# A change to a kernel

A Trainium2 kernel in raw Bass. Each change is traced through the code before it is run; then its result is given, and at the end why.

## The inputs

From the reference program:

~~~python
D_MODEL = 1024
BATCH = 1
SEQ = 256
DEPTH = 2
DEC_BATCH = 1
DEC_SEQ = 256
PAST_LEN = 128
RET_HEADS = 4
RET_HEAD_DIM = 128
RET_WIDTH = RET_HEADS * RET_HEAD_DIM
DIFF_HEADS = 4
DIFF_HEAD_DIM = 64
DIFF_V_DIM = 2 * DIFF_HEAD_DIM
DIFF_WIDTH = DIFF_HEADS * DIFF_V_DIM
MIX_WIDTH = RET_WIDTH + DIFF_WIDTH
IN_COLS = 4 * RET_WIDTH + 3 * DIFF_WIDTH
D_FF = 2816
CHUNK = 128
Q_BLOCK = 128
REL_BUCKETS = 32
REL_MAX_DIST = 128
ROPE_BASE = 10000.0
EPS = 1e-6
kernel_name = "hybrid_retention_diffattn_macaron_encoder"
_drawn_inputs = setup_inputs
def setup_inputs(seed: int = 0) -> dict:
    key = jax.random.key(seed)
    ks = jax.random.split(key, 24)
    f32 = jnp.float32
    nrm = lambda k, s, sc: jax.random.normal(k, s, f32) * sc
    gain = lambda k, s: 1.0 + 0.02 * jax.random.normal(k, s, f32)
    gamma = 1.0 - 2.0 ** (-5.0 - np.arange(RET_HEADS, dtype=np.float32))
    base_logit = jnp.asarray(np.log(gamma / (1.0 - gamma)), f32)
    decay_logit = jnp.broadcast_to(base_logit, (DEPTH, 2, RET_HEADS)) + 0.01 * jax.random.normal(ks[8], (DEPTH, 2, RET_HEADS), f32)
    return {
        "x_prompt": jax.random.normal(ks[0], (BATCH, SEQ, D_MODEL), f32),
        "x_sample": jax.random.normal(ks[1], (DEC_BATCH, DEC_SEQ, D_MODEL), f32),
        "ffn1_norm": gain(ks[2], (DEPTH, D_MODEL)),
        "ffn1_wg": nrm(ks[3], (DEPTH, D_MODEL, D_FF), D_MODEL ** -0.5),
        "ffn1_wu": nrm(ks[4], (DEPTH, D_MODEL, D_FF), D_MODEL ** -0.5),
        "ffn1_wd": nrm(ks[5], (DEPTH, D_FF, D_MODEL), D_FF ** -0.5),
        "mix_norm": gain(ks[6], (DEPTH, D_MODEL)),
        "w_in": nrm(ks[7], (DEPTH, D_MODEL, IN_COLS), D_MODEL ** -0.5),
        "ret_decay_logit": decay_logit,
        "ret_gn_g": gain(ks[9], (DEPTH, RET_WIDTH)),
        "diff_qn_g": gain(ks[10], (DEPTH, 2, DIFF_HEAD_DIM)),
        "diff_kn_g": gain(ks[11], (DEPTH, 2, DIFF_HEAD_DIM)),
        "diff_lambda": nrm(ks[12], (DEPTH, 4, DIFF_HEAD_DIM), 0.1),
        "diff_subln_g": gain(ks[13], (DEPTH, DIFF_V_DIM)),
        "rel_bias_table": nrm(ks[14], (REL_BUCKETS, DIFF_HEADS), 0.1),
        "w_out": nrm(ks[15], (DEPTH, MIX_WIDTH, D_MODEL), MIX_WIDTH ** -0.5),
        "ffn2_norm": gain(ks[16], (DEPTH, D_MODEL)),
        "ffn2_wg": nrm(ks[17], (DEPTH, D_MODEL, D_FF), D_MODEL ** -0.5),
        "ffn2_wu": nrm(ks[18], (DEPTH, D_MODEL, D_FF), D_MODEL ** -0.5),
        "ffn2_wd": nrm(ks[19], (DEPTH, D_FF, D_MODEL), D_FF ** -0.5),
        "final_norm": gain(ks[20], (DEPTH, D_MODEL)),
    }
def setup_inputs(seed=0):
    import zlib
    import numpy as np
    out = dict(_drawn_inputs(seed))
    spreads = {}
    factors = {'ffn1_norm': 3.123,
     'ret_gn_g': 5.029,
     'diff_qn_g': 4.049,
     'diff_kn_g': 4.202,
     'diff_subln_g': 3.411,
     'ffn2_norm': 5.377}
    for name, (base, spread) in spreads.items():
        noise = np.random.default_rng([zlib.crc32(name.encode()), seed]).standard_normal(out[name].shape)
        drawn = base * np.exp(spread * noise) if base else spread * noise
        out[name] = __import__('jax').numpy.asarray(drawn.astype(out[name].dtype))
    for name, factor in factors.items():
        out[name] = (out[name] * factor).astype(out[name].dtype)
    return out
~~~

## The kernel

This version passes the check below. Parts that the changes do not touch are left out, as marked.

~~~python
import math
from contextlib import ExitStack
import numpy as np
import concourse.bass as bass
from concourse import mybir
F32 = mybir.dt.float32
F32R = mybir.dt.float32r
ALU = mybir.AluOpType
ACT = mybir.ActivationFunctionType
AX = mybir.AxisListType
P = 128
DEPTH = 2
SEQ = 256
BATCHES = 2
T = SEQ * BATCHES
D_MODEL = 1024
KD = D_MODEL // P
# ... lines 18 to 20 left out
HEADS = 4
QT = SEQ // P
EPS = 1e-6
WIN = SEQ + P
LINE = 512
HALF = P // 2
assert sum(CHUNKS) == NF
UT = 8
SLOTS = 4
RAW = 2
AHEAD = SLOTS
FFN_UNITS = 2 * NF + KD * len(CHUNKS)
PROJ_TILES = 28
UNITS = 2 * FFN_UNITS + PROJ_TILES + KD
U_ATT = FFN_UNITS
U_OUT = U_ATT + PROJ_TILES
# ... lines 37 to 52 stand in the diff
def at_step(when, count, t):
    return next((n for n in range(count) if when(n) == t), None)
TURNS = []
PAIRS = []
for _t in range(STEPS):
    if (_n := at_step(turn_at, N_ITEMS, _t)) is not None:
        TURNS.append(("a", _n))
    if 1 <= _t <= PROJ_TILES and TILES[_t - 1][0] in ("dv", "rv"):
        TURNS.append(TILES[_t - 1])
# ... lines 62 to 65 left out
PAR = {}
# ... lines 67 to 69 left out
    PAR[_name] = slice(_at, _at + _n)
    _at += _n
N_PAR = _at
# ... lines 73 to 76 left out
def build(nc, x, w_gu, w_dn, w_p, w_o, par, lam_vec, table, one_hot, cossin, rel, ident_in, centre_in, y):
    with ExitStack() as ctx:
        def sb(name, shape, dt=F32):
            return ctx.enter_context(nc.sbuf_tensor(name, shape, dt))
# ... lines 81 to 85 left out
        hg_hi = sb("hg_hi", [P, KD, T], F32R)
        hg_lo = sb("hg_lo", [P, KD, T], F32R)
        a_hi = sb("a_hi", [P, UT, T], F32R)
        a_lo = sb("a_lo", [P, UT, T], F32R)
        raw = sb("raw", [P, RAW, UT * P])
        w_hi = sb("w_hi", [P, SLOTS, UT, P], F32R)
        w_lo = sb("w_lo", [P, SLOTS, UT, P], F32R)
        s1 = sb("s1", [P, 2, T])
        s2 = sb("s2", [P, 2, T])
        s3 = sb("s3", [P, 2, T])
        s4 = sb("s4", [P, 2, T])
        acc = sb("acc", [P, T])
        sq = sb("sq", [P, 2, T])
        rms = sb("rms", [P, T])
        dkq = sb("dkq", [P, 2, 2, T])
        rkq = sb("rkq", [P, 2, 2, T])
        v = sb("v", [P, T // P, HEADS, P])
        rg = sb("rg", [P, HEADS, T])
# ... lines 104 to 110 stand in the diff
        ident = sb("ident", [P, P])
        centre = sb("centre", [P, P])
        ones = sb("ones", [P, P])
        blocks = sb("blocks", [P, P])
        pr = sb("pr", [P, N_PAR])
# ... lines 116 to 128 stand in the diff
        banks += [pair[:, 0, :], pair[:, 1, :]] + [bank(f"bank{i}", [P, T]) for i in range(4, 8)]
        banks = [b[:, :] if i not in (2, 3) else b for i, b in enumerate(banks)]
        gate_up = [(banks[0], banks[1]), (banks[2], banks[3])]
        down = [banks[4], banks[5]]
        proj = [banks[0], banks[1]]
        out_banks = [banks[0], banks[1], banks[4], banks[5]]
        turned, o_diff, stat, o_ret = banks[4], banks[5], banks[6], banks[7]
        line_dram = nc.dram_tensor("bias_lines", (HEADS, P, LINE), F32, kind="Internal").ap()
        per_layer = {}
        def signal(name, count):
            handle = sem(name)
            per_layer[id(handle)] = count
            return handle
        def at(signal_, l, n):
            count = per_layer[id(signal_)]
            return l * count + n if count else n
# ... lines 145 to 150 stand in the diff
        bias_in = signal("bias_in", 0)
        consts = signal("consts", 0)
        lines_done = signal("lines_done", 0)
        lines_ready = signal("lines_ready", 0)
# ... lines 155 to 178 left out
        proj_free = signal("proj_free", PROJ_TILES)
# ... lines 180 to 183 left out
        turn_done = signal("turn_done", len(TURNS))
        turn_free = signal("turn_free", len(TURNS))
        pair_done = signal("pair_done", len(PAIRS))
        pair_free = signal("pair_free", len(PAIRS))
        max_ready = signal("max_ready", N_ITEMS)
# ... lines 189 to 193 left out
        sub_rms = signal("sub_rms", HEADS)
# ... lines 195 to 204 left out
        dve_step = signal("dve_step", DVE_STEPS)
# ... lines 206 to 220 left out
        def stat_index(which, i=0):
            order = [("mix", 0)]
            for t in range(STEPS):
                if 1 <= t <= PROJ_TILES and TILES[t - 1][0] in ("dk", "dq"):
                    order.append(("qk", 2 * TILES[t - 1][1] + (TILES[t - 1][0] == "dq")))
                if (hd := at_step(subln_at, HEADS, t)) is not None:
                    order.append(("sub", hd))
                if (hd := at_step(ret_var_at, HEADS, t)) is not None:
                    order.append(("ret", hd))
            order += [("ffn2", 0), ("final", 0)]
            assert len(order) == STATS
            return order.index((which, i))
# ... lines 233 to 241 stand in the diff
            def load_ffn(l, f, u0):
                for c, (n, u, j) in enumerate(chunk_at):
                    with sp.Fori(0, n // 2) as i:
                        for s in range(4):
                            load(l, u0 + u + 4 * i + s, s,
                                 w_gu[l * (4 * NF) + (2 * NF * f + 2 * j) + 4 * i + s], UT)
                    if f == 0 and c == 0:
                        sp.wait_ge(up_ready, at(up_ready, l, 1))
                        sp.dma_start(pr[:, :], par[l]).then_inc(par_in, 16)
                        sp.dma_start(cs[:, :, :], cossin).then_inc(par_in, 16)
                        sp.dma_start(a_t[:, 0, :].rearrange("p (a b) -> p a b", a=1), lam_vec[l]).then_inc(par_in, 16)
                        sp.dma_start(o_d[:, 0:WIN], rel[0]).then_inc(par_in, 16)
                        sp.dma_start(o_r[:, 0:WIN], rel[1]).then_inc(par_in, 16)
                        with sp.If(l < 1):
                            sp.wait_ge(lines_ready, at(lines_ready, 0, 1))
                            out = bass.AP(lines.tensor, lines.offset, [list(lines.ap[0]), [0, P], [1, LINE]])
                            sp.dma_start(line_dram, out).then_inc(bias_in, 16)
                            sp.wait_ge(bias_in, at(bias_in, 0, 16))
                            skew = bass.AP(line_dram.tensor, line_dram.offset + P - 1,
                                           [[LINE - 1, P], [P * LINE, HEADS], [1, WIN]])
                            sp.dma_start(bias[:, :, :], skew).then_inc(bias_in, 16)
# ... lines 263 to 266 left out
            with sp.Fori(0, DEPTH) as l:
                load_ffn(l, 0, 0)
                with sp.Fori(0, PROJ_TILES // 4) as i:
                    for s in range(4):
                        load(l, U_ATT + 4 * i + s, s, w_p[l * PROJ_TILES + 4 * i + s], UT)
                with sp.Fori(0, KD // 4) as i:
                    for s in range(4):
                        load(l, U_OUT + 4 * i + s, s, w_o[l * KD + 4 * i + s], UT)
                load_ffn(l, 1, U_FFN2)
            for k in range(KD):
                sp.wait_ge(h_ready, at(h_ready, DEPTH - 1, H_UPDATES + k + 1))
                sp.dma_start(y[:, k, :], h[:, k, :]).then_inc(out_dma, 16)
# ... lines 279 to 287 stand in the diff
            pool.memset(rms[:, :], 1.0).then_inc(consts, 1)
# ... lines 289 to 298 stand in the diff
                pool.tensor_tensor(w_lo[:, s, 0:tiles, :].rearrange("p a b -> p (a b)"), raw[:, s % RAW, 0:n],
                                   w_hi[:, s, 0:tiles, :].rearrange("p a b -> p (a b)").bitcast(F32),
                                   ALU.subtract).then_inc(lo_done, 1)
            def lo_run(l, u, units, tiles):
# ... lines 303 to 305 left out
            with pool.Fori(0, DEPTH) as l:
                for u0 in (0, U_FFN2):
                    for n, u, _ in chunk_at:
                        lo_run(l, u0 + u, 2 * n, UT)
                        lo_run(l, u0 + u + 2 * n, KD, n)
                    if u0 == 0:
                        lo_run(l, U_ATT, PROJ_TILES + KD, UT)
        @block.tensor
        def _(pe):
            def three(out, w, m_hi, m_lo, first, last):
                s, k = w
# ... lines 317 to 322 stand in the diff
                        before(k)
                    last = three(out, (s, k), m_hi[:, k, :], m_lo[:, k, :], k == 0, k == tiles - 1)
                return last
            def statistic(l, weights, source, index):
                if index:
                    pe.wait_ge(stat_free, at(stat_free, l, index))
                pe.matmul(stat, weights[:, :], source, start=True, stop=True).then_inc(stat_done, 1)
            def ffn(l, f, u0):
# ... lines 331 to 333 left out
                def hg_tile(k):
                    pe.wait_ge(hg_ready, at(hg_ready, l, n0 * KD + k + 1))
                for c, (n, u, j) in enumerate(chunk_at):
                    def gate_and_up(i, first):
                        for b in range(2):
# ... lines 339 to 357 stand in the diff
                    if c == 0:
                        gate_and_up(0, True)
                        start = 1
                    with pe.Fori(start, n // 2) as i:
                        gate_and_up(i, False)
                    with pe.Fori(0, KD // 4) as i:
                        for s in range(4):
                            pe.wait_ge(lo_done, at(lo_done, l, u0 + u + 2 * n + 4 * i + s + 1 + RAW))
                            pe.wait_ge(h_ready, at(h_ready, l, KD + (first_out + c) * KD + 4 * i + s - 1))
                            pe.wait_ge(a_ready, at(a_ready, l, j0 + j + n - 1))
                            def before(k):
                                if k == n - 1:
                                    pe.wait_ge(a_ready, at(a_ready, l, j0 + j + n))
# ... lines 371 to 376 stand in the diff
                        pe.wait_ge(lo_done, at(lo_done, l, U_ATT + t + 1 + RAW))
                        if t >= 2:
                            pe.wait_ge(proj_free, at(proj_free, l, t - 1))
                        before = (lambda k: pe.wait_ge(hg_ready, at(hg_ready, l, KD + k + 1))) if t == 0 else None
                        last = product(proj[t % 2], s, hg_hi, hg_lo, KD, before)
                        last.then_inc(proj_done, 1)
                    if t == 0:
                        pe.wait_ge(acc_done, at(acc_done, l, KD))
                        statistic(l, ones, acc[:, :], stat_index("mix"))
                    kind, hd = TILES[t - 1] if 1 <= t <= PROJ_TILES else (None, 0)
                    if kind in ("dk", "dq"):
                        i = 2 * hd + (kind == "dq")
                        pe.wait_ge(qk_sq, at(qk_sq, l, i + 1))
                        statistic(l, blocks, sq[:, i % 2, :], stat_index("qk", i))
                    if (n := at_step(turn_at, N_ITEMS, t)) is not None:
                        pe.wait_ge(soft_ready, at(soft_ready, l, n + 1))
                        use = TURNS.index(("a", n))
                        if use:
                            pe.wait_ge(turn_free, at(turn_free, l, use))
                        for kt in range(QT):
# ... lines 397 to 403 stand in the diff
                        pe.wait_ge(turn_free, at(turn_free, l, TURNS.index(("a", n)) + 1))
                        if b == 0 and hd_n:
                            pe.wait_ge(o_d_ready, at(o_d_ready, l, hd_n))
                        for kt in range(QT):
# ... lines 408 to 426 stand in the diff
                        pe.wait_ge(qk_ready, at(qk_ready, l, 2 * hd_n + 2))
                        if use:
                            pe.wait_ge(pair_free, at(pair_free, l, use))
                        k_, q_ = dkq[:, hd_n % 2, 0, :], dkq[:, hd_n % 2, 1, :]
                        for half in range(2):
                            rows = slice(half * HALF, (half + 1) * HALF)
                            for j in range(QT):
                                q0 = b * SEQ + (QT - 1 - j) * P
# ... lines 435 to 440 stand in the diff
                        k_, q_ = rkq[:, hd_n % 2, 0, :], rkq[:, hd_n % 2, 1, :]
                        for b in range(2):
                            for j in range(QT):
                                k0 = b * SEQ + (QT - 1 - j) * P
                                last = pe.matmul(pair[:, b, j * SEQ:(j + 1) * SEQ], k_[:, k0:k0 + P],
                                                 q_[:, b * SEQ:(b + 1) * SEQ], start=True, stop=True)
                        last.then_inc(pair_done, 1)
                    if (hd_n := at_step(subln_at, HEADS, t)) is not None:
# ... lines 449 to 453 left out
                    if (hd_n := at_step(ret_mixv_at, HEADS, t)) is not None:
                        pe.wait_ge(pair_free, at(pair_free, l, PAIRS.index(("r", hd_n)) + 1))
                        pe.wait_ge(turn_free, at(turn_free, l, TURNS.index(("rv", hd_n)) + 1))
                        if hd_n:
                            pe.wait_ge(o_ret_free, at(o_ret_free, l, hd_n))
                        for b in range(2):
                            for j in range(QT):
                                last = pe.matmul(o_ret[:, b * SEQ:(b + 1) * SEQ], v[:, b * QT + QT - 1 - j, hd_n, :],
                                                 s4[:, b, j * SEQ:(j + 1) * SEQ], start=j == 0, stop=j == QT - 1)
                        last.then_inc(ret_mixv, 1)
# ... lines 464 to 469 left out
            def out_part(l, outs, ks):
                for o in outs:
                    if ks[0] == 0:
                        pe.wait_ge(lo_done, at(lo_done, l, U_OUT + o + 1 + RAW))
                        if o < 2:
                            pe.wait_ge(proj_free, at(proj_free, l, PROJ_TILES - 1 + o))
                        elif o == 2:
                            pe.wait_ge(turn_free, at(turn_free, l, len(TURNS)))
                        else:
                            pe.wait_ge(o_d_ready, at(o_d_ready, l, HEADS))
                    for k in ks:
                        if o == outs[0]:
                            pe.wait_ge(mix_ready, at(mix_ready, l, k + 1))
                        last = three(out_banks[o], (o, k), a_hi[:, k, :], a_lo[:, k, :], k == 0, k == KD - 1)
                    if ks[-1] == KD - 1:
                        last.then_inc(out_done, 1)
# ... lines 486 to 502 stand in the diff
            with pe.Fori(0, DEPTH) as l:
                ffn(l, 0, 0)
                attention(l)
# ... lines 506 to 508 left out
                statistic(l, ones, acc[:, :], stat_index("final"))
        @block.scalar
        def _(act):
            def split(l, s, tiles, nth, done=None):
                act.wait_ge(raw_in[s % RAW], at(raw_in[s % RAW], l, 16 * (nth + 1)))
                if done:
                    act.wait_ge(done[0], at(done[0], l, done[1]))
                act.activation(w_hi[:, s, 0:tiles, :].rearrange("p a b -> p (a b)"), raw[:, s % RAW, 0:tiles * P],
                               ACT.Copy).then_inc(hi_done, 1)
# ... lines 518 to 535 left out
            def factor(l, index, out, scale, done):
                act.wait_ge(stat_done, at(stat_done, l, index + 1))
                ins = act.activation(out, stat, ACT.Ln, bias=eps[:, 0:1], scale=scale)
                ins.then_inc(stat_free, 1)
                act.wait_ge(stat_free, at(stat_free, l, index + 1))
                act.activation(out, out, ACT.Exp, scale=-0.5).then_inc(done, 1)
# ... lines 542 to 559 left out
            def ffn(l, f, u0):
                j0 = f * NF
                for c, (n, u, j) in enumerate(chunk_at):
# ... lines 563 to 580 left out
                    last = n // 2 - 1
# ... lines 582 to 595 left out
            def layer_functions(l, part):
                if part == 0:
                    act.wait_ge(log_exp, at(log_exp, l, 1))
                    act.activation(lg[:, 2, :], lg[:, 1, :], ACT.Exp, scale=-1.0).then_inc(log_done, 1)
                    act.wait_ge(log_exp, at(log_exp, l, 2))
                    act.activation(lam[:, 0:2], lam[:, 0:2], ACT.Exp).then_inc(log_done, 1)
                elif part == 2:
                    for i in range(HEADS):
                        act.wait_ge(decay_arg, at(decay_arg, l, i + 1))
                        act.activation(decay[:, i, :], decay[:, i, :], ACT.Exp).then_inc(decay_exp, 1)
            def attention(l):
                factor(l, stat_index("mix"), rms[:, :], 1.0, rms_ready)
                for t in range(STEPS):
                    kind, hd = TILES[t] if t < PROJ_TILES else (None, 0)
                    if t < PROJ_TILES:
                        ahead(l, U_ATT + t)
                    if kind == "rg":
                        act.wait_ge(proj_free, at(proj_free, l, t + 1))
                        act.activation(rg[:, hd, :], rg[:, hd, :], ACT.Silu).then_inc(rg_ready, 1)
                        if hd == HEADS - 1:
                            act.preload_act_table_set("natural_log_exp_and_others")
                    if kind in ("dk", "dq"):
                        i = 2 * hd + (kind == "dq")
                        act.wait_ge(proj_free, at(proj_free, l, t + 1))
                        act.activation(sq[:, i % 2, :], dkq[:, hd % 2, i % 2, :], ACT.Square).then_inc(qk_sq, 1)
                    kind, hd = TILES[t - 1] if 1 <= t <= PROJ_TILES else (None, 0)
# ... lines 622 to 624 left out
                    if (n := at_step(turn_at, N_ITEMS, t)) is not None:
                        use = TURNS.index(("a", n))
                        act.wait_ge(turn_done, at(turn_done, l, use + 1))
                        if n:
                            act.wait_ge(mixv_done, at(mixv_done, l, n))
                        act.activation(flat(a_t[:, :, :]), turned, ACT.Copy).then_inc(turn_free, 1)
                    if kind in ("dv", "rv"):
                        use = TURNS.index((kind, hd))
                        act.wait_ge(turn_done, at(turn_done, l, use + 1))
                        act.activation(v[:, :, hd, :], turned.rearrange("p (a b) -> p a b", b=P), ACT.Copy)\
                            .then_inc(turn_free, 1)
# ... lines 636 to 648 stand in the diff
                        if hd_n:
                            act.wait_ge(mix_ready, at(mix_ready, l, MIX_ORDER.index(("d", hd_n - 1)) + 1))
                        act.activation(s3[:, 1, :], o_diff, ACT.Square).then_inc(o_d_sq, 1)
                        act.activation(o_d[:, :], o_diff, ACT.Copy).then_inc(o_d_ready, 1)
# ... lines 653 to 671 stand in the diff
            act.wait_ge(consts, at(consts, 0, 6))
            with act.Fori(0, DEPTH) as l:
                ffn(l, 0, 0)
                attention(l)
                for k in range(KD):
                    if k < 4:
                        ahead(l, U_OUT + k)
# ... lines 679 to 684 left out
        def _(dve):
# ... lines 686 to 696 left out
            def add_square(l, norm, k):
                dve.wait_ge(sq_done, at(sq_done, l, norm * KD + k + 1))
                if k == 0:
                    dve.tensor_copy(acc[:, :], sq[:, 0, :]).then_inc(acc_done, 1)
                else:
                    dve.wait_ge(acc_done, at(acc_done, l, norm * KD + k))
                    dve.tensor_tensor(acc[:, :], acc[:, :], sq[:, k % 2, :], ALU.add).then_inc(acc_done, 1)
            def add_next_square(l, start, k):
                dve.wait_ge(sq_next_done, at(sq_next_done, l, start + k + 1))
                if k == 0:
                    dve.tensor_copy(acc_next[:, :], sq_next[0]).then_inc(acc_next_done, 1)
# ... lines 708 to 755 left out
            def layer_functions(l, part):
# ... lines 757 to 775 left out
                elif part == 1:
# ... lines 777 to 787 left out
                    for odd in (13, 11, 9, 7, 5, 3):
                        dve.scalar_tensor_tensor(out=q_, in0=q_, scalar=1.0 / odd, in1=p_, op0=ALU.add, op1=ALU.mult).then_inc(dve_step, 1)
                        dve.wait_ge(dve_step, next_step(l))
                    dve.scalar_tensor_tensor(out=t_, in0=q_, scalar=1.0, in1=s_, op0=ALU.add, op1=ALU.mult).then_inc(dve_step, 1)
# ... lines 792 to 797 left out
                elif part == 2:
                    for i in range(HEADS):
                        dve.tensor_scalar(decay[:, i, :], o_r[:, 0:WIN], log_gamma[:, HEADS + i:HEADS + i + 1], None,
                                          ALU.mult).then_inc(dve_step, 1)
                        dve.wait_ge(dve_step, next_step(l))
                        dve.scalar_tensor_tensor(out=decay[:, i, :], in0=o_d[:, 0:WIN], scalar=log_gamma[:, i:i + 1],
                                                 in1=decay[:, i, :], op0=ALU.mult, op1=ALU.add).then_inc(decay_arg, 1)
                else:
                    for i in range(HEADS):
                        dve.wait_ge(decay_exp, at(decay_exp, l, i + 1))
                        dve.tensor_scalar(decay[:, i, :], decay[:, i, :], float(P) ** -0.5, None, ALU.mult).then_inc(dve_step, 1)
# ... lines 809 to 813 left out
            def mixed(l, which, source):
                k = MIX_ORDER.index(which)
                dve.tensor_copy(a_hi[:, k, :], source).then_inc(dve_step, 1)
                dve.wait_ge(dve_step, next_step(l))
                dve.tensor_tensor(a_lo[:, k, :], source, a_hi[:, k, :].bitcast(F32), ALU.subtract)\
                    .then_inc(mix_ready, 1)
            def attention(l):
                dve.wait_ge(rms_ready, at(rms_ready, l, 2))
                dve.wait_ge(bias_in, at(bias_in, 0, 32))
# ... lines 823 to 841 stand in the diff
                    if t == 1:
                        for i in range(2):
                            dve.tensor_tensor(cs[:, i, :], cs[:, i, :], rms[:, :], ALU.mult).then_inc(dve_step, 1)
                            dve.wait_ge(dve_step, next_step(l))
                    kind, hd = TILES[t - 1] if 1 <= t <= PROJ_TILES else (None, 0)
                    if kind in ("dk", "dq"):
                        i = 2 * hd + (kind == "dq")
                        dve.wait_ge(qk_rms, at(qk_rms, l, i + 1))
                        row = dkq[:, hd % 2, i % 2, :]
                        dve.scalar_tensor_tensor(out=row, in0=row, scalar=Q_GAIN if i % 2 else par_at("kn_g"),
                                                 in1=s2[:, i % 2, :], op0=ALU.mult, op1=ALU.mult).then_inc(qk_ready, 1)
# ... lines 853 to 863 stand in the diff
                                                pair[:, :, :].rearrange("p a (j k) -> p a j k", j=QT),
                                                windows2(decay, hd_n), ALU.mult)
# ... lines 866 to 872 stand in the diff
                    if (hd_n := at_step(ret_var_at, HEADS, t)) is not None:
                        if hd_n:
                            dve.wait_ge(mix_ready, at(mix_ready, l, MIX_ORDER.index(("r", hd_n - 1)) + 1))
                        dve.wait_ge(ret_rms, at(ret_rms, l, hd_n + 1))
                        dve.scalar_tensor_tensor(out=o_r[:, :], in0=o_ret, scalar=par_at("gn_g", hd_n),
                                                 in1=s2[:, 1, :], op0=ALU.mult, op1=ALU.mult).then_inc(o_ret_free, 1)
# ... lines 879 to 881 left out
                        dve.tensor_tensor(o_r[:, :], o_r[:, :], rg[:, hd_n, :], ALU.mult).then_inc(dve_step, 1)
                        dve.wait_ge(dve_step, next_step(l))
                        mixed(l, ("r", hd_n), o_r[:, :])
            def take_over(l, t):
                kind, hd = TILES[t]
                source = proj[t % 2]
                dve.wait_ge(proj_done, at(proj_done, l, t + 1))
                if kind in ("rk", "rq"):
                    dst = rkq[:, hd % 2, int(kind == "rq"), :]
# ... lines 891 to 895 left out
                    dve.tensor_tensor(cross[0:HALF], source[HALF:P], cs[HALF:P, 1, :], ALU.mult)
                    dve.tensor_tensor(cross[HALF:P], source[0:HALF], cs[0:HALF, 1, :], ALU.mult).then_inc(proj_free, 1)
                    dve.wait_ge(proj_free, at(proj_free, l, t + 1))
                    dve.tensor_tensor(dst, dst, cross, ALU.add).then_inc(rot_ready, 1)
                    return
                if kind in ("dk", "dq"):
                    if hd >= 2:
                        dve.wait_ge(pair_done, at(pair_done, l, PAIRS.index(("d", 2 * (hd - 2) + 1)) + 1))
                    dst = dkq[:, hd % 2, int(kind == "dq"), :]
# ... lines 905 to 911 stand in the diff
                lo_part(0, 0, k, par_at("next_ffn1_g", k))
            for k in range(KD):
                add_next_square(0, 0, k)
            dve.wait_ge(lines_done, at(lines_done, 0, 1))
            dve.tensor_copy(lines, stat[0:HEADS, :]).then_inc(lines_ready, 1)
            for k in range(KD):
                dve.memset(token[:, RAW + k:RAW + k + 1], 0.0).then_inc(h_ready, 1)
            with dve.Fori(0, DEPTH) as l:
                steps[0] = 0
                dve.wait_ge(next_stat_done, at(next_stat_done, l, 1))
                dve.tensor_tensor(acc[:, :], o_ret, rms[:, :], ALU.mult).then_inc(dve_step, 1)
                dve.wait_ge(dve_step, next_step(l))
                dve.tensor_tensor(acc[:, :], acc[:, :], rms[:, :], ALU.mult).then_inc(next_mean, 1)
                dve.wait_ge(next_factor, at(next_factor, l, 1))
                dve.tensor_tensor(rms[:, :], rms[:, :], acc[:, :], ALU.mult).then_inc(rms_ready, 1)
# ... lines 927 to 934 left out
                for k in range(KD):
                    dve.scalar_tensor_tensor(out=h[:, k, :], in0=h[:, k, :], scalar=par_at("final_g", k), in1=rms[:, :],
                                             op0=ALU.mult, op1=ALU.mult).then_inc(h_ready, 1)
# ... lines 938 to 945 left out
def kernel(**inputs):
# ... lines 947 to 958 left out
        for which, name in enumerate(("wg", "wu")):
# ... lines 960 to 971 left out
    par = np.zeros((DEPTH, P, N_PAR), f32)
# ... lines 973 to 975 left out
        for name, value in (("mix_g", gains(a["mix_norm"][l])), ("ffn2_g", gains(a["ffn2_norm"][l])),
                            ("final_g", gains(a["final_norm"][l])),
                            ("next_ffn1_g", gains(a["ffn1_norm"][(l + 1) % DEPTH])),
                            ("qn_g", a["diff_qn_g"][l].reshape(P, 1)), ("kn_g", a["diff_kn_g"][l].reshape(P, 1)),
                            ("subln_g", a["diff_subln_g"][l].reshape(P, 1)), ("gn_g", gains(a["ret_gn_g"][l])),
                            ("decay", a["ret_decay_logit"][l].reshape(1, -1)),
# ... lines 982 to 984 left out
    one_hot = np.zeros((32, LINE), f32)
# ... lines 986 to 1006 left out
~~~

## The check

Each version is built for the chip and then run in the instruction-level simulator with its race detector on. The run must end, and the outputs must be finite and agree with the reference within bounds. A version can fail by a data race, a semaphore race, a deadlock, NaN or inf, wrong values, a read of memory that it has not written, or a refusal by the build. The simulator fills memory that was never written with NaN and refuses most reads of bytes that still belong to an earlier tile.

## Change 1, to the kernel above

~~~diff
--- before.py
+++ after.py
@@ -37,16 +37,16 @@
 U_FFN2 = U_OUT + KD
 TILES = ([("rg", h) for h in range(HEADS)] + [("dv", h) for h in range(HEADS)]
          + [(k, h) for h in range(HEADS) for k in ("dk", "dq")]
-         + [("rv", h) for h in range(HEADS)]
-         + [(k, h) for h in range(HEADS) for k in ("rk", "rq")])
+         + [("rk", 0), ("rq", 0)] + [("rv", h) for h in range(HEADS)]
+         + [(k, h) for h in range(1, HEADS) for k in ("rk", "rq")])
 COLUMN = {"rq": 0, "rk": 4, "rv": 8, "rg": 12, "dq": 16, "dk": 20, "dv": 24}
 MIX_ORDER = [("d", h) for h in range(HEADS)] + [("r", h) for h in range(HEADS)]
 STEPS = 31
 N_ITEMS = HEADS * BATCHES
 def scores_at(n): return 11 + n
-def turn_at(n): return 12 + n
-def mixv_at(n): return 13 + n
-def subln_at(h): return 15 + 2 * h
+def turn_at(n): return 13 + n
+def mixv_at(n): return 14 + n
+def subln_at(h): return 16 + 2 * h
 def ret_scores_at(h): return 22 + 2 * h
 def ret_mixv_at(h): return 23 + 2 * h
 def ret_var_at(h): return 24 + 2 * h
@@ -104,7 +104,7 @@
         cs = sb("cs", [P, 2, T])
         decay = sb("decay", [P, HEADS, WIN])
         bias = sb("bias", [P, HEADS, WIN])
-        soft = sb("soft", [P, 2, QT, SEQ])
+        soft = [sb("soft", [P, 2, QT, SEQ])[:, :, :, :], s1[:, :, :].rearrange("p a (j k) -> p a j k", j=QT)]
         a_t = sb("a_t", [P, QT, SEQ])
         o_d = sb("o_d", [P, T])
         o_r = sb("o_r", [P, T])
@@ -116,13 +116,16 @@
         eps = sb("eps", [P, 1])
         token = sb("token", [P, RAW + KD])
         next_gain = sb("next_gain", [P, KD])
-        neg_max = sb("neg_max", [P, 2 * QT])
-        den = sb("den", [P, 2 * QT])
+        neg_max = sb("neg_max", [P, 2, 2 * QT])
+        den = sb("den", [P, 2, 2 * QT])
         lg = sb("lg", [P, 8, 2 * HEADS])
         lam = sb("lam", [P, 6])
         NEG_LAM, Q_GAIN, SUB_GAIN = (lam[:, i:i + 1] for i in (2, 3, 4))
         acc_next = o_d
-        sq_next = [soft[:, i].rearrange("p a b -> p (a b)") for i in range(2)]
+        sq_next = [soft[0][:, i].rearrange("p a b -> p (a b)") for i in range(2)]
+        values = {("dv", hd): s1[:, hd % 2, :] for hd in range(HEADS)}
+        values |= {("rv", hd): (acc[:, :], s4[:, 1, :])[hd % 2] for hd in range(HEADS)}
+        sub_factor = sq[:, 0, :]
         lines = dkq[0:HEADS, 0, 0, :]
         banks = [bank(f"bank{i}", [P, T]) for i in range(2)]
         pair = bank("pair", [P, 2, T])
@@ -145,6 +148,7 @@
         raw_in = [signal(f"raw_in{s}", 16 * UNITS // RAW) for s in range(RAW)]
         hi_done = signal("hi_done", UNITS)
         lo_done = signal("lo_done", UNITS)
+        table_in = signal("table_in", 0)
         const_in = signal("const_in", 0)
         x_in = [signal(f"x_in{i}", 0) for i in range(KD // 2)]
         first_gain_in = signal("first_gain_in", 0)
@@ -233,9 +237,6 @@
         block = ctx.enter_context(nc.Block())
         @block.sync
         def _(sp):
-            sp.dma_start(pr[:, PAR["next_ffn1_g"]], par[DEPTH - 1][:, PAR["next_ffn1_g"]]).then_inc(first_gain_in, 16)
-            for i in range(KD // 4):
-                sp.dma_start(h[:, 2 * i:2 * i + 2, :], x[:, 2 * i:2 * i + 2, :]).then_inc(x_in[i], 16)
             def load(l, u, s, src, tiles):
                 sp.wait_ge(lo_done, at(lo_done, l, u + 1))
                 sp.dma_start(raw[:, s % RAW, 0:tiles * P], src).then_inc(raw_in[s % RAW], 16)
@@ -279,9 +280,10 @@
             sp.wait_ge(out_dma, at(out_dma, 0, 16 * KD))
         @block.gpsimd
         def _(pool):
-            for dst, src in ((s1[0:32, 0, :], one_hot), (s1[0:32, 1, 0:HEADS], table), (ident[:, :], ident_in),
-                             (centre[:, :], centre_in)):
-                pool.dma_start(dst, src).then_inc(const_in, 16)
+            for i in range(RAW):
+                pool.memset(token[:, i:i + 1], 0.0).then_inc(lo_done, 1)
+            for dst, src in ((s1[0:32, 1, 0:HEADS], table), (s1[0:32, 0, :], one_hot)):
+                pool.dma_start(dst, src).then_inc(table_in, 16)
             pool.memset(ones[:, :], 1.0 / D_MODEL).then_inc(consts, 1)
             pool.memset(blocks[:, :], 0.0).then_inc(consts, 1)
             pool.memset(eps[:, :], EPS).then_inc(consts, 1)
@@ -289,10 +291,9 @@
             pool.wait_ge(consts, at(consts, 0, 4))
             for q in range(2):
                 pool.memset(blocks[q * HALF:(q + 1) * HALF, q * HALF:(q + 1) * HALF], 1.0 / HALF).then_inc(consts, 1)
+            for dst, src in ((ident[:, :], ident_in), (centre[:, :], centre_in)):
+                pool.dma_start(dst, src).then_inc(const_in, 16)
             pool.wait_ge(consts, at(consts, 0, 6))
-            for i in range(RAW):
-                pool.memset(token[:, i:i + 1], 0.0).then_inc(lo_done, 1)
-            pool.wait_ge(lo_done, at(lo_done, 0, RAW))
             def lo(l, u, s, tiles):
                 pool.wait_ge(hi_done, at(hi_done, l, u + 1))
                 n = tiles * P
@@ -317,6 +318,17 @@
                 pe.matmul(out, w_hi[:, s, k, :], m_hi, start=first, stop=False)
                 pe.matmul(out, w_hi[:, s, k, :], m_lo, start=False, stop=False)
                 return pe.matmul(out, w_lo[:, s, k, :], m_hi, start=False, stop=last)
+            def fresh_product(l, out, u, s, m_hi, m_lo, before=None):
+                pe.wait_ge(hi_done, at(hi_done, l, u + 1))
+                for k in range(UT):
+                    if before:
+                        before(k)
+                    pe.matmul(out, w_hi[:, s, k, :], m_hi[:, k, :], start=k == 0, stop=False)
+                    pe.matmul(out, w_hi[:, s, k, :], m_lo[:, k, :], start=False, stop=False)
+                pe.wait_ge(lo_done, at(lo_done, l, u + 1 + RAW))
+                for k in range(UT):
+                    last = pe.matmul(out, w_lo[:, s, k, :], m_hi[:, k, :], start=False, stop=k == UT - 1)
+                return last
             def product(out, s, m_hi, m_lo, tiles, before=None):
                 for k in range(tiles):
                     if before:
@@ -339,19 +351,22 @@
                             for which in range(2):
                                 s = 2 * b + which
                                 unit = u0 + u + 4 * i + s
-                                pe.wait_ge(lo_done, at(lo_done, l, unit + 1 + RAW))
+                                if not first or s:
+                                    pe.wait_ge(lo_done, at(lo_done, l, unit + 1 + RAW))
                                 if not first and which == 0:
                                     pe.wait_ge(up_ready, at(up_ready, l, j0 + j + 2 * i + b - 1))
                                 if first and s == 0 and f == 1:
                                     pe.wait_ge(h_ready, at(h_ready, l, KD + len(CHUNKS) * KD + 6))
-                                before = hg_tile if first and s == 0 else None
-                                last = product(gate_up[b][which], s, hg_hi, hg_lo, KD, before)
+                                if first and s == 0:
+                                    last = fresh_product(l, gate_up[b][which], unit, s, hg_hi, hg_lo, hg_tile)
+                                else:
+                                    last = product(gate_up[b][which], s, hg_hi, hg_lo, KD)
                                 last.then_inc(gu_done, 1)
-                                if first and s == 0 and f == 0:
+                                if first and s == 1 and f == 0:
                                     pe.wait_ge(acc_next_done, at(acc_next_done, l, KD))
                                     pe.matmul(o_ret, ones[:, :], acc_next[:, :], start=True, stop=True)\
                                         .then_inc(next_stat_done, 1)
-                                elif first and s == 0:
+                                elif first and s == 1:
                                     pe.wait_ge(acc_done, at(acc_done, l, 2 * KD))
                                     statistic(l, ones, acc[:, :], stat_index("ffn2"))
                     start = 0
@@ -371,6 +386,7 @@
                             last = product(down[s % 2], s, a_hi, a_lo, n, before)
                             last.then_inc(out_done, 1)
             def attention(l):
+                pe.wait_ge(const_in, at(const_in, 0, 16 * 2))
                 for t in range(STEPS):
                     if t < PROJ_TILES:
                         s = t % SLOTS
@@ -397,7 +413,7 @@
                             for j in range(QT):
                                 q0 = (QT - 1 - j) * P
                                 last = pe.transpose(turned[:, kt * SEQ + q0:kt * SEQ + q0 + P],
-                                                    soft[:, 0, j, kt * P:(kt + 1) * P], ident[:, :])
+                                                    soft[n % 2][:, 0, j, kt * P:(kt + 1) * P], ident[:, :])
                         last.then_inc(turn_done, 1)
                     if (n := at_step(mixv_at, N_ITEMS, t)) is not None:
                         hd_n, b = n // 2, n % 2
@@ -408,19 +424,6 @@
                             last = pe.matmul(o_diff[:, b * SEQ:(b + 1) * SEQ], v[:, b * QT + kt, hd_n, :],
                                              a_t[:, kt, :], start=kt == 0, stop=kt == QT - 1)
                         last.then_inc(mixv_done, 1)
-                    if kind in ("dv", "rv"):
-                        use = TURNS.index((kind, hd))
-                        pe.wait_ge(proj_free, at(proj_free, l, t))
-                        if use:
-                            pe.wait_ge(turn_free, at(turn_free, l, use))
-                        for tt in range(T // P):
-                            value = s1[:, hd % 2, tt * P:(tt + 1) * P]
-                            if kind == "dv":
-                                last = pe.transpose(turned[:, tt * P:(tt + 1) * P], value, ident[:, :])
-                            else:
-                                last = pe.matmul(turned[:, tt * P:(tt + 1) * P], value, centre[:, :], start=True,
-                                                 stop=True)
-                        last.then_inc(turn_done, 1)
                     if (n := at_step(scores_at, N_ITEMS, t)) is not None:
                         hd_n, b = n // 2, n % 2
                         use = PAIRS.index(("d", n))
@@ -435,6 +438,19 @@
                                 last = pe.matmul(pair[:, half, j * SEQ:(j + 1) * SEQ], q_[rows, q0:q0 + P],
                                                  k_[rows, b * SEQ:(b + 1) * SEQ], start=True, stop=True)
                         last.then_inc(pair_done, 1)
+                    if kind in ("dv", "rv"):
+                        use = TURNS.index((kind, hd))
+                        pe.wait_ge(proj_free, at(proj_free, l, t))
+                        if use:
+                            pe.wait_ge(turn_free, at(turn_free, l, use))
+                        for tt in range(T // P):
+                            value = values[kind, hd][:, tt * P:(tt + 1) * P]
+                            if kind == "dv":
+                                last = pe.transpose(turned[:, tt * P:(tt + 1) * P], value, ident[:, :])
+                            else:
+                                last = pe.matmul(turned[:, tt * P:(tt + 1) * P], value, centre[:, :], start=True,
+                                                 stop=True)
+                        last.then_inc(turn_done, 1)
                     if (hd_n := at_step(ret_scores_at, HEADS, t)) is not None:
                         pe.wait_ge(rot_ready, at(rot_ready, l, 2 * hd_n + 2))
                         pe.wait_ge(pair_free, at(pair_free, l, PAIRS.index(("r", hd_n))))
@@ -486,17 +502,10 @@
             def finish_out(l):
                 out_part(l, range(4), range(7, 8))
                 for o in range(4, KD):
-                    pe.wait_ge(hi_done, at(hi_done, l, U_OUT + o + 1))
                     pe.wait_ge(h_ready, at(h_ready, l, KD + len(CHUNKS) * KD + o - 3))
-                    s, out = o % SLOTS, out_banks[o % 4]
-                    for k in range(KD):
-                        pe.matmul(out, w_hi[:, s, k, :], a_hi[:, k, :], start=k == 0, stop=False)
-                        pe.matmul(out, w_hi[:, s, k, :], a_lo[:, k, :], start=False, stop=False)
-                    pe.wait_ge(lo_done, at(lo_done, l, U_OUT + o + 1 + RAW))
-                    for k in range(KD):
-                        last = pe.matmul(out, w_lo[:, s, k, :], a_hi[:, k, :], start=False, stop=k == KD - 1)
+                    last = fresh_product(l, out_banks[o % 4], U_OUT + o, o % SLOTS, a_hi, a_lo)
                     last.then_inc(out_done, 1)
-            pe.wait_ge(const_in, at(const_in, 0, 16 * 4))
+            pe.wait_ge(table_in, at(table_in, 0, 16 * 2))
             pe.matmul(stat[0:HEADS, :], s1[0:32, 1, 0:HEADS], s1[0:32, 0, :], start=True, stop=True)\
                 .then_inc(lines_done, 1)
             pe.wait_ge(consts, at(consts, 0, 6))
@@ -636,13 +645,14 @@
                     if (n := at_step(scores_at, N_ITEMS, t)) is not None:
                         act.wait_ge(max_ready, at(max_ready, l, n + 1))
                         for i in range(2 * QT):
-                            row = soft[:, i // QT, i % QT, :]
-                            ins = act.activation(row, row, ACT.Exp, bias=neg_max[:, i:i + 1], accum_out=den[:, i:i + 1])
+                            row = soft[n % 2][:, i // QT, i % QT, :]
+                            ins = act.activation(row, row, ACT.Exp, bias=neg_max[:, n % 2, i:i + 1],
+                                                 accum_out=den[:, n % 2, i:i + 1])
                         ins.then_inc(exp_done, 1)
                     if (hd_n := at_step(ret_var_at, HEADS, t)) is not None:
                         factor(l, stat_index("ret", hd_n), s2[:, 1, :], D_MODEL / P, ret_rms)
                     if (hd_n := at_step(subln_at, HEADS, t)) is not None:
-                        factor(l, stat_index("sub", hd_n), s4[:, 0, :], D_MODEL / P, sub_rms)
+                        factor(l, stat_index("sub", hd_n), sub_factor, D_MODEL / P, sub_rms)
                     if (n := at_step(mixv_at, N_ITEMS, t)) is not None and n % 2:
                         hd_n = n // 2
                         act.wait_ge(mixv_done, at(mixv_done, l, n + 1))
@@ -653,19 +663,21 @@
                     if (hd_n := at_step(ret_mixv_at, HEADS, t)) is not None:
                         act.wait_ge(ret_mixv, at(ret_mixv, l, hd_n + 1))
                         act.activation(s3[:, 1, :], o_ret, ACT.Square).then_inc(ret_sq, 1)
-            for i in range(KD // 4, KD // 2):
+            act.dma_start(pr[:, PAR["next_ffn1_g"]], par[DEPTH - 1][:, PAR["next_ffn1_g"]]).then_inc(first_gain_in, 16)
+            for i in range(KD // 2):
                 act.dma_start(h[:, 2 * i:2 * i + 2, :], x[:, 2 * i:2 * i + 2, :]).then_inc(x_in[i], 16)
             act.preload_act_table_set("natural_log_exp_and_others")
             act.wait_ge(first_gain_in, at(first_gain_in, 0, 16))
-            split(0, 0, UT, 0)
             for k in range(KD):
                 if k % 2 == 0:
+                    if k < 4:
+                        split(0, k // 2, UT, 0)
                     act.wait_ge(x_in[k // 2], at(x_in[k // 2], 0, 16))
                 act.activation(hg_hi[:, k, :], h[:, k, :], ACT.Copy, scale=par_at("next_ffn1_g", k))\
                     .then_inc(hg_hi_done, 1)
             for k in range(KD):
-                if k < AHEAD - 1:
-                    split(0, k + 1, UT, (k + 1) // RAW)
+                if k in (2, 6):
+                    split(0, 2 + k // 4, UT, 1)
                 if k >= 2:
                     act.wait_ge(acc_next_done, at(acc_next_done, 0, k - 1))
                 act.activation(sq_next[k % 2], h[:, k, :], ACT.Square).then_inc(sq_next_done, 1)
@@ -823,19 +835,21 @@
                 for t in range(STEPS):
                     if (n := at_step(turn_at, N_ITEMS, t)) is not None:
                         dve.wait_ge(exp_done, at(exp_done, l, n + 1))
-                        dve.reciprocal(den[:, :], den[:, :]).then_inc(dve_step, 1)
+                        weights, sums = soft[n % 2], den[:, n % 2, :]
+                        dve.reciprocal(sums, sums).then_inc(dve_step, 1)
                         dve.wait_ge(dve_step, next_step(l))
-                        dve.tensor_scalar(den[:, QT:2 * QT], den[:, QT:2 * QT], NEG_LAM, None, ALU.mult).then_inc(dve_step, 1)
+                        dve.tensor_scalar(sums[:, QT:2 * QT], sums[:, QT:2 * QT], NEG_LAM, None, ALU.mult)\
+                            .then_inc(dve_step, 1)
                         dve.wait_ge(dve_step, next_step(l))
                         for j in range(QT):
-                            ins = dve.tensor_scalar(soft[:, 1, j, :], soft[:, 1, j, :], den[:, QT + j:QT + j + 1], None,
-                                                    ALU.mult)
+                            ins = dve.tensor_scalar(weights[:, 1, j, :], weights[:, 1, j, :], sums[:, QT + j:QT + j + 1],
+                                                    None, ALU.mult)
                         ins.then_inc(dve_step, 1)
                         dve.wait_ge(dve_step, next_step(l))
                         for j in range(QT):
-                            ins = dve.scalar_tensor_tensor(out=soft[:, 0, j, :], in0=soft[:, 0, j, :],
-                                                           scalar=den[:, j:j + 1], in1=soft[:, 1, j, :], op0=ALU.mult,
-                                                           op1=ALU.add)
+                            ins = dve.scalar_tensor_tensor(out=weights[:, 0, j, :], in0=weights[:, 0, j, :],
+                                                           scalar=sums[:, j:j + 1], in1=weights[:, 1, j, :],
+                                                           op0=ALU.mult, op1=ALU.add)
                         ins.then_inc(soft_ready, 1)
                     if t < PROJ_TILES:
                         take_over(l, t)
@@ -853,11 +867,13 @@
                     if (n := at_step(scores_at, N_ITEMS, t)) is not None:
                         use = PAIRS.index(("d", n))
                         dve.wait_ge(pair_done, at(pair_done, l, use + 1))
-                        dve.tensor_tensor(soft[:, :, :, :], pair[:, :, :].rearrange("p a (j k) -> p a j k", j=QT),
+                        if n >= 2:
+                            dve.wait_ge(turn_done, at(turn_done, l, TURNS.index(("a", n - 2)) + 1))
+                        dve.tensor_tensor(soft[n % 2], pair[:, :, :].rearrange("p a (j k) -> p a j k", j=QT),
                                           windows2(bias, n // 2), ALU.add).then_inc(pair_free, 1)
                         dve.wait_ge(pair_free, at(pair_free, l, use + 1))
-                        dve.tensor_reduce(neg_max[:, :], soft[:, :, :, :].rearrange("p a j k -> p (a j) k"), AX.X, ALU.max,
-                                          negate=True).then_inc(max_ready, 1)
+                        dve.tensor_reduce(neg_max[:, n % 2, :], soft[n % 2].rearrange("p a j k -> p (a j) k"), AX.X,
+                                          ALU.max, negate=True).then_inc(max_ready, 1)
                     if (hd_n := at_step(ret_scores_at, HEADS, t)) is not None:
                         dve.wait_ge(pair_done, at(pair_done, l, PAIRS.index(("r", hd_n)) + 1))
                         ins = dve.tensor_tensor(s4[:, :, :].rearrange("p a (j k) -> p a j k", j=QT),
@@ -866,7 +882,7 @@
                         ins.then_inc(pair_free, 1)
                     if (hd_n := at_step(subln_at, HEADS, t)) is not None:
                         dve.wait_ge(sub_rms, at(sub_rms, l, hd_n + 1))
-                        dve.scalar_tensor_tensor(out=o_d[:, :], in0=o_d[:, :], scalar=SUB_GAIN, in1=s4[:, 0, :],
+                        dve.scalar_tensor_tensor(out=o_d[:, :], in0=o_d[:, :], scalar=SUB_GAIN, in1=sub_factor,
                                                  op0=ALU.mult, op1=ALU.mult).then_inc(dve_step, 1)
                         dve.wait_ge(dve_step, next_step(l))
                         mixed(l, ("d", hd_n), o_d[:, :])
@@ -905,7 +921,9 @@
                 elif kind == "rg":
                     dst = rg[:, hd, :]
                 else:
-                    dst = s1[:, hd % 2, :]
+                    if (kind, hd) in (("rv", 2), ("rv", 3)):
+                        dve.wait_ge(turn_done, at(turn_done, l, TURNS.index((kind, hd - 2)) + 1))
+                    dst = values[kind, hd]
                 dve.tensor_tensor(dst, source, rms[:, :], ALU.mult).then_inc(proj_free, 1)
             dve.wait_ge(first_gain_in, at(first_gain_in, 0, 16))
             for k in range(KD):
~~~

### Trace

1. Hunks in order.
 - `TILES`: rk0/rq0 move before the rv tiles. `turn_at`, `mixv_at`, `subln_at` each shift one step later.
 - `soft` becomes two buffers, the second a view of `s1`; `neg_max` and `den` gain a second half.
 - New names: `values` (s1, acc, s4[:,1]), `sub_factor` (sq[:,0]), semaphore `table_in`.
 - SP loses the gain and x DMAs. Pool moves the token memsets first, drops the `lo_done` wait and splits its constant DMAs.
 - PE gains `fresh_product`, moves the first FFN statistic to s==1, waits `const_in` in attention, and places scores before the value turns.
 - ACT issues the gain and x DMAs and respaces the four first splits.
 - DVE indexes `soft[n % 2]`, waits on `turn_done`, and routes values.

2. Schedule by number. rg is tiles 0-3, dv 4-7, dk/dq 8-15, rk0 16, rq0 17, rv 18-21, rk1..rq3 22-27. Scores run at steps 11-18, turns 13-20, mixv 14-21, subln 16,18,20,22, rv turns 19-22, ret scores 22,24,26,28. `TURNS` is dv0-3 (0-3), a0-a5 (4-9), a6 10, rv0 11, a7 12, rv1 13, rv2 14, rv3 15. PE and ACT both do "a" before rv within a step, matching that order.

3. Does the turned bank deadlock at step 19? PE transposes a6 after `turn_free` 10, then mixv 5 after a5 is freed. It then waits `turn_free` 11 for rv0. ACT frees a6 after `mixv_done` 6, which mixv 5 supplies earlier in PE's queue. Satisfiable. At step 20, a7 needs `turn_free` 12, given by ACT's rv0 copy at step 19.

4. Is a soft buffer overwritten early? Scores n=2 (step 13) write soft[0] after `dve.wait_ge(turn_done, ... ("a", n - 2)) + 1)`. PE's a0 turn at step 13 needs `soft_ready` 1, which DVE produces at the start of its own step 13. No cycle. For n=7 (step 18), the wait is on a5, done by PE at step 18 from DVE work already issued. n=0 and n=1 have no predecessor in the layer.

5. soft[1] is s1, which also holds dv values. dv3 is read by PE at step 8; soft[1] is first written at DVE step 12 behind `pair_done` of scores 1, a later PE matmul. The Trainium skill states that matmuls complete in program order, so the read is over. dv2 over dv0 at t=6 is likewise behind `proj_done` 7, issued after the step 5 turn. FFN reuse of s1 comes after PE's a7 transposes.

6. `neg_max` and `den` halves: DVE writes `neg_max` half n%2 only after waiting `exp_done` n-1 at the turn of n-2. ACT writes `den` half n%2 after `max_ready` n+1, later than DVE's use of that half in the same step. Both are ordered.

7. Does the dkq guard close a loop? dk3 (tile 14) waits `pair_done` for d3, PE step 14. Ahead of it stand turn a1 (`soft_ready` 2, issued by DVE before `take_over(14)`), mixv 0 and `pair_free` for d2 from DVE step 13. All are available. For tile 12, PE step 12 has no turn ahead of scores 1.

8. rv values. rv0 goes to acc at t=18, rv1 to s4[:,1] at t=19; rv2 and rv3 wait for the turns of rv0 and rv1 at PE steps 19 and 20, ahead of anything they need from DVE steps 20 and 21. acc's earlier reader is the mix statistic, finished before `rms_ready`. Does ret score 0 overwrite rv3 in s4[:,1] at step 22? PE issues the rv3 matmuls before ret scores 0, and DVE writes s4 only after that `pair_done`. Closed.

9. v slots: ACT's rv2 copy at step 21 overwrites head 2, last read by mixv 5 at PE step 19. rv3 at step 22 overwrites head 3, last read by mixv 7 at step 21. The rv turns come after those matmuls, and ACT waits `turn_done`.

10. `sub_factor`. Its last square user is i=6, read by PE at step 15. ACT's factor at step 16 waits on a later stat. The next overwrite at step 18 follows ACT's step 17 wait on `mix_ready` for d0, which comes after DVE's read. Stat order at step 16 is qk7, then sub0, on PE and in `stat_index`. s3[:,1] for sub3 is read at step 22; ACT rewrites it at 23 after that factor.

11. rkq: rot_ready 2 arrives at t=17, before ret scores 0 at 22; rk1/rq1 arrive at 22,23, before 24. The definition of `cross` is left out. It now runs at steps 16 and 17, so an alias with s1 or sq[:,0] would matter. The printed lines show none.

12. `fresh_product` waits `hi_done` u+1 for w_hi and `lo_done` u+1+RAW for w_lo. For unit 0 these are 1 and 3, the two tokens plus the first subtract. `hg_tile(k)` precedes both hi and lo operands of tile k. The group starts at k=0 and stops at the final lo matmul, UT = KD = 8. In `finish_out` it reproduces the removed lines exactly.

13. Moving the statistic behind s==1 adds a need for unit 1's lo before rms exists. In the preamble ACT splits slots 0,1 in the first loop and 2,3 at k=2 and k=6, with `nth` 0,0,1,1. The raw_in targets are 16,16,32,32. Load 2 needs `lo_done` 3, which follows `hi_done` 1. No split waits for the statistic. Entering each layer the same four-ahead count must hold. The split placement before the ffn2 factor is left out; no printed line shows a cycle.

14. Startup. The SP wait `lo_done` 1 is met by Pool's first token memset. Removing Pool's `lo_done` wait leaves all increments on one queue, with consts waits between them and the first subtract, and the token bytes are never read. `table_in` 32 covers both s1 tables; `const_in` 32 covers ident and centre before any transpose. Both waits are for the full total, as the Trainium skill requires of DMA semaphores. x and gain DMAs keep their own semaphores, and ACT issues them before waiting. The later `par` DMA overwrites pr only after `up_ready`, past the gain use.

15. Operands: the s1 rearrange gives [P,2,2,256], matching pair's view. `soft[0][:, i]` flattens to 512. Added SBUF is a few bytes. The number of `dve_step` increments is unchanged.

16. Weighing: no fault found in printed lines. The riskiest new access is the rv3 value in s4[:,1] against ret score 0, closed by `pair_done` following the rv turn on PE. Remaining doubt lies in `cross` and ACT's split order. The forecast is a pass.

Verdict before the run: it passes the check (chance of passing: 83 in 100).

### Result

The version passed the check.

## Why change 1 passed

A near version failed with a data race:

~~~text
RaceCondition: Single-core race (core 0)
READ(v) without proper synchronization with prior op WRITE(v) which is Activation instruction #248, but this READ is only synchronized with Activation instructions through #247.
Prior Instruction I-5960 : ACT Activation wait:S[turn_done]>=R[Activation_tmp_5957] out=[dt.float32@v_set+384:[[2048, 128], [512, 4], [1, 128]]] in=[dt.float32@bank4_set:[[512, 128], [1, 512]], 0, 1, 0] func=ActivationFunctionType.Copy  update:S[turn_free]++1
[cut]
~~~

From that version to this one:

~~~diff
--- before.py
+++ after.py
@@ -38,6 +38,6 @@
 TILES = ([("rg", h) for h in range(HEADS)] + [("dv", h) for h in range(HEADS)]
          + [(k, h) for h in range(HEADS) for k in ("dk", "dq")]
-         + [("rv", h) for h in range(HEADS)]
-         + [(k, h) for h in range(HEADS) for k in ("rk", "rq")])
+         + [("rk", 0), ("rq", 0)] + [("rv", h) for h in range(HEADS)]
+         + [(k, h) for h in range(1, HEADS) for k in ("rk", "rq")])
 COLUMN = {"rq": 0, "rk": 4, "rv": 8, "rg": 12, "dq": 16, "dk": 20, "dv": 24}
 MIX_ORDER = [("d", h) for h in range(HEADS)] + [("r", h) for h in range(HEADS)]
~~~

`v` keeps each head's values in one slot. The `dv` values of head 3 are read by `mixv_at(7)` at step 21, and the `rv` values of head 3 later replace them.

In the passing version `rv3` is tile 21. PE therefore issues its turn at step 22, after item 7's matmuls. ACT's copy into `v[:, :, hd, :]` waits on `turn_done` for that turn. The Trainium skill states that matmuls complete in program order, so the `dv3` read is over. The line that keeps this is `+ [("rk", 0), ("rq", 0)] + [("rv", h) for h in range(HEADS)]`.

With `rv` at tiles 16 to 19, `rv3` turns at step 20. Then `turn_free` for `("a", 7)` is 15 and for `("rv", 3)` is 16. At step 21 item 7 waits only for 15, so ACT's `rv3` copy may land before, during or after the read.

The message fits: the write is at `v_set+384`, head 3's offset, and the read is covered only through #247, not #248. The printed part does not name the reader; item 7's matmuls are the likely one. The deciding rule is the message's: a read must be synchronized with a prior write of the same bytes. A wait of item 7 for 16 instead of 15 would still leave `rv3` values where `dv3` is needed.

The trace in hindsight. The forecast was right. Step 9 decided it: "rv3 at step 22 overwrites head 3, last read by mixv 7 at step 21", and recounting gives the same. Step 16 nevertheless ranked `s4[:,1]` as the riskiest access rather than this slot. Step 12 is false in "it reproduces the removed lines exactly": the removed code waited `hi_done` before `h_ready`, and the new code waits `h_ready` first; both still precede the matmuls. The doubts about `cross` (step 11) and the ACT splits (step 13) rested on left-out lines. The pass settles them for the simulator only; the chip was not run.

To carry over. When a schedule of tiles or items is reordered and two kinds of data share a slot, compare the step of the last reader of the old kind with the step of the first write of the new kind, for the last head as well as the first.
